# Grouping of the low-weight matmuls per feature job on TensorE, and the matching schedule of VectorE's low splits

A Trainium2 kernel in raw Bass, reviewed for correctness before it was run.

## The reference

~~~python
import math
import jax, jax.numpy as jnp
from jax import lax
import numpy as np
D_MODEL = 2048
BATCH = 1
SEQ = 256
DEPTH = 1
HEAD_DIM = 128
D_MIX = D_MODEL
GLA_HEADS = D_MIX // 2 // HEAD_DIM
GLA_DK = HEAD_DIM // 2
GLA_DV = HEAD_DIM
GLA_RANK = 16
GLA_TAU = 16.0
GLA_CHUNK = 64
FOX_HEADS = D_MIX // 4 // HEAD_DIM
FOX_BLOCK = 128
MEM_HEADS = 4
MEM_TOKENS = 256
N_OUT_HEADS = GLA_HEADS + FOX_HEADS + MEM_HEADS
D_FF = 4 * D_MODEL
EPS = 1e-6
def _in_widths():
    return (
        GLA_HEADS * GLA_DK,
        GLA_HEADS * GLA_DK,
        GLA_HEADS * GLA_DV,
        GLA_HEADS * GLA_DV,
        GLA_RANK,
        FOX_HEADS * HEAD_DIM,
        FOX_HEADS * HEAD_DIM,
        FOX_HEADS * HEAD_DIM,
        FOX_HEADS * HEAD_DIM,
        FOX_HEADS,
        MEM_HEADS * HEAD_DIM,
        MEM_HEADS * HEAD_DIM,
    )
def _split_points():
    pts, acc = [], 0
    for w in _in_widths()[:-1]:
        acc += w
        pts.append(acc)
    return pts
def rms_norm(x, g):
    xf = x.astype(jnp.float32)
    y = xf * lax.rsqrt(jnp.mean(xf * xf, axis=-1, keepdims=True) + EPS)
    return (y * g.astype(jnp.float32)).astype(x.dtype)
def _heads(t, h):
    return t.reshape(t.shape[0], t.shape[1], h, -1).transpose(0, 2, 1, 3)
def gla_chunked(q, k, v, log_a):
    B, H, S, DK = q.shape
    DV = v.shape[-1]
    C = GLA_CHUNK
    n = S // C
    def to_chunks(t):
        return t.reshape(B, H, n, C, t.shape[-1]).transpose(2, 0, 1, 3, 4)
    qc = to_chunks(q * (DK ** -0.5))
    kc, vc, gc = to_chunks(k), to_chunks(v), to_chunks(log_a)
    causal = jnp.tril(jnp.ones((C, C), dtype=bool))[:, :, None]
    def step(state, xs):
        qi, ki, vi, gi = xs
        b = jnp.cumsum(gi.astype(jnp.float32), axis=2)
        inter = jnp.einsum('bhck,bhkv->bhcv', qi * jnp.exp(b), state)
        rel = b[:, :, :, None, :] - b[:, :, None, :, :]
        decay = jnp.exp(jnp.where(causal, rel, -jnp.inf))
        scores = jnp.einsum('bhik,bhijk,bhjk->bhij', qi.astype(jnp.float32), decay,
                            ki.astype(jnp.float32))
        intra = jnp.einsum('bhij,bhjv->bhiv', scores, vi.astype(jnp.float32))
        b_last = b[:, :, -1:, :]
        new_state = (jnp.exp(b_last[:, :, 0, :])[..., None] * state
                     + jnp.einsum('bhck,bhcv->bhkv', ki * jnp.exp(b_last - b),
                                  vi.astype(jnp.float32)))
        return new_state, inter + intra
    state0 = jnp.zeros((B, H, DK, DV), jnp.float32)
    _, out = lax.scan(step, state0, (qc, kc, vc, gc))
    return out.transpose(1, 2, 0, 3, 4).reshape(B, H, S, DV)
def forgetting_attention(q, k, v, log_f):
    B, H, S, D = q.shape
    scale = D ** -0.5
    c = jnp.cumsum(log_f.astype(jnp.float32), axis=-1)
    outs = []
    for i in range(S // FOX_BLOCK):
        q0, q1 = i * FOX_BLOCK, (i + 1) * FOX_BLOCK
        qb, kb, vb = q[:, :, q0:q1], k[:, :, :q1], v[:, :, :q1]
        logits = (jnp.einsum('bhqd,bhkd->bhqk', qb, kb).astype(jnp.float32) * scale
                  + c[:, :, q0:q1, None] - c[:, :, None, :q1])
        mask = (q0 + jnp.arange(FOX_BLOCK))[:, None] >= jnp.arange(q1)[None, :]
        p = jax.nn.softmax(jnp.where(mask, logits, -jnp.inf), axis=-1)
        outs.append(jnp.einsum('bhqk,bhkd->bhqd', p.astype(v.dtype), vb))
    return jnp.concatenate(outs, axis=2)
def first_inputs(seed: int = 0) -> dict:
    key = jax.random.key(seed)
    ks = jax.random.split(key, 20)
    n = jax.random.normal
    d_in = sum(_in_widths())
    return {
        "x": n(ks[0], (BATCH, SEQ, D_MODEL), jnp.float32),
        "mem": n(ks[1], (BATCH, MEM_TOKENS, D_MODEL), jnp.float32),
        "attn_norm_g": 1.0 + 0.02 * n(ks[2], (D_MODEL,), jnp.float32),
        "w_in": n(ks[3], (D_MODEL, d_in), jnp.float32) * D_MODEL ** -0.5,
        "gla_a_w2": n(ks[4], (GLA_RANK, GLA_HEADS * GLA_DK), jnp.float32) * GLA_RANK ** -0.5,
        "gla_a_b": 0.5 * n(ks[5], (GLA_HEADS * GLA_DK,), jnp.float32),
        "fox_f_b": 3.0 + 0.5 * n(ks[6], (FOX_HEADS,), jnp.float32),
        "fox_q_norm_g": 1.0 + 0.02 * n(ks[7], (HEAD_DIM,), jnp.float32),
        "fox_k_norm_g": 1.0 + 0.02 * n(ks[8], (HEAD_DIM,), jnp.float32),
        "mem_norm_g": 1.0 + 0.02 * n(ks[9], (D_MODEL,), jnp.float32),
        "w_mem_kv": n(ks[10], (D_MODEL, 2 * MEM_HEADS * HEAD_DIM), jnp.float32) * D_MODEL ** -0.5,
        "mem_q_norm_g": 1.0 + 0.02 * n(ks[11], (HEAD_DIM,), jnp.float32),
        "mem_k_norm_g": 1.0 + 0.02 * n(ks[12], (HEAD_DIM,), jnp.float32),
        "out_norm_g": 1.0 + 0.02 * n(ks[13], (N_OUT_HEADS * HEAD_DIM,), jnp.float32),
        "w_out": n(ks[14], (N_OUT_HEADS * HEAD_DIM, D_MODEL), jnp.float32) * (N_OUT_HEADS * HEAD_DIM) ** -0.5,
        "mlp_norm_g": 1.0 + 0.02 * n(ks[15], (D_MODEL,), jnp.float32),
        "w_up": n(ks[16], (D_MODEL, D_FF), jnp.float32) * D_MODEL ** -0.5,
        "w_down": n(ks[17], (D_FF, D_MODEL), jnp.float32) * D_FF ** -0.5,
    }
def first_block(x, mem, attn_norm_g, w_in, gla_a_w2, gla_a_b, fox_f_b, fox_q_norm_g,
              fox_k_norm_g, mem_norm_g, w_mem_kv, mem_q_norm_g, mem_k_norm_g,
              out_norm_g, w_out, mlp_norm_g, w_up, w_down):
    B, S, _ = x.shape
    h = x
    for _layer in range(DEPTH):
        xn = rms_norm(h, attn_norm_g)
        proj = xn @ w_in
        (gq, gk, gv, gg, ga, fq, fk, fv, fg, ff, mq, mg) = jnp.split(proj, _split_points(), axis=-1)
        log_a = jax.nn.log_sigmoid((ga @ gla_a_w2 + gla_a_b).astype(jnp.float32)) / GLA_TAU
        gla_o = gla_chunked(_heads(gq, GLA_HEADS), _heads(gk, GLA_HEADS),
                            _heads(gv, GLA_HEADS), _heads(log_a, GLA_HEADS))
        gla_o = gla_o.astype(x.dtype).transpose(0, 2, 1, 3)
        fq_h = rms_norm(_heads(fq, FOX_HEADS), fox_q_norm_g)
        fk_h = rms_norm(_heads(fk, FOX_HEADS), fox_k_norm_g)
        log_f = jax.nn.log_sigmoid((ff + fox_f_b).astype(jnp.float32)).transpose(0, 2, 1)
        fox_o = forgetting_attention(fq_h, fk_h, _heads(fv, FOX_HEADS), log_f)
        fox_o = fox_o.astype(x.dtype).transpose(0, 2, 1, 3)
        mn = rms_norm(mem, mem_norm_g)
        mk, mv = jnp.split(mn @ w_mem_kv, 2, axis=-1)
        mk = rms_norm(mk.reshape(B, mem.shape[1], MEM_HEADS, HEAD_DIM), mem_k_norm_g)
        mv = mv.reshape(B, mem.shape[1], MEM_HEADS, HEAD_DIM)
        mq_h = rms_norm(mq.reshape(B, S, MEM_HEADS, HEAD_DIM), mem_q_norm_g)
        m_logits = jnp.einsum('bshd,bmhd->bhsm', mq_h, mk).astype(jnp.float32) * HEAD_DIM ** -0.5
        m_p = jax.nn.softmax(m_logits, axis=-1)
        mem_o = jnp.einsum('bhsm,bmhd->bshd', m_p.astype(mv.dtype), mv)
        o = jnp.concatenate([gla_o, fox_o, mem_o], axis=2)
        o = rms_norm(o, out_norm_g.reshape(N_OUT_HEADS, HEAD_DIM)).reshape(B, S, -1)
        gate = jnp.concatenate([jax.nn.silu(gg), jax.nn.sigmoid(fg), jax.nn.sigmoid(mg)], axis=-1)
        h = h + (o * gate) @ w_out
        u = jax.nn.relu(rms_norm(h, mlp_norm_g) @ w_up)
        h = h + (u * u) @ w_down
    return h
N_MIXERS = 2
N_A_LAYERS = (DEPTH + N_MIXERS - 1) // N_MIXERS
N_B_LAYERS = DEPTH // N_MIXERS
HGRN_EXPAND = 128
HGRN_HEADS = D_MODEL // HGRN_EXPAND
HGRN_KEY_DIM = HGRN_HEADS * HGRN_EXPAND
HGRN_HEAD_V = D_MODEL // HGRN_HEADS
CHUNK = 64
CONV_WIDTH = 3
FFN_DIM = 5632
def rmsnorm(x, w):
    x32 = x.astype(jnp.float32)
    y = x32 * lax.rsqrt(jnp.mean(x32 * x32, axis=-1, keepdims=True) + EPS)
    return (y * w.astype(jnp.float32)).astype(x.dtype)
def dwconv3(z, w):
    L = z.shape[1]
    zp = jnp.pad(z, ((0, 0), (1, 1), (0, 0)))
    return w[0] * zp[:, :L] + w[1] * zp[:, 1:L + 1] + w[2] * zp[:, 2:]
def chunked_gated_recurrence(q, k, log_f, v):
    N, H, L, K = q.shape
    V = v.shape[-1]
    n_chunks = L // CHUNK
    def to_chunks(t):
        return t.reshape(N, H, n_chunks, CHUNK, t.shape[-1]).transpose(2, 0, 1, 3, 4)
    causal_in_chunk = jnp.tril(jnp.ones((CHUNK, CHUNK), dtype=bool))[:, :, None]
    def step(S, inp):
        qi, ki, gi, vi = inp
        b = jnp.cumsum(gi, axis=2)
        inter = jnp.einsum('nhtk,nhkv->nhtv', qi * jnp.exp(b), S)
        diff = b[:, :, :, None, :] - b[:, :, None, :, :]
        decay = jnp.exp(jnp.where(causal_in_chunk, diff, -jnp.inf))
        scores = jnp.einsum('nhtk,nhsk,nhtsk->nhts', qi, ki, decay)
        intra = jnp.einsum('nhts,nhsv->nhtv', scores, vi)
        b_last = b[:, :, -1]
        k_dec = ki * jnp.exp(b_last[:, :, None, :] - b)
        S_new = jnp.exp(b_last)[..., None] * S + jnp.einsum('nhck,nhcv->nhkv', k_dec, vi)
        return S_new, inter + intra
    S0 = jnp.zeros((N, H, K, V), jnp.float32)
    _, o = lax.scan(step, S0, (to_chunks(q), to_chunks(k), to_chunks(log_f), to_chunks(v)))
    return o.transpose(1, 2, 0, 3, 4).reshape(N, H, L, V)
def hgrn2_mixer(h, w_in, w_out, g_norm_w, lb_fwd, lb_bwd):
    B_, L, _ = h.shape
    K, D = HGRN_KEY_DIM, D_MODEL
    u = h @ w_in
    q, f_f, f_b, v, g = jnp.split(u, [K, 2 * K, 3 * K, 3 * K + D], axis=-1)
    q = jax.nn.silu(q)
    def gates(f_raw, lb):
        f = lb + (1.0 - lb) * jax.nn.sigmoid(f_raw.astype(jnp.float32))
        return 1.0 - f, jnp.log(f)
    k_f, lf_f = gates(f_f, lb_fwd)
    k_b, lf_b = gates(f_b, lb_bwd)
    def heads(t, d):
        return t.reshape(t.shape[0], L, HGRN_HEADS, d).transpose(0, 2, 1, 3).astype(jnp.float32)
    rev = lambda t: t[:, ::-1]
    qs = heads(jnp.concatenate([q, rev(q)], axis=0), HGRN_EXPAND)
    ks = heads(jnp.concatenate([k_f, rev(k_b)], axis=0), HGRN_EXPAND)
    ls = heads(jnp.concatenate([lf_f, rev(lf_b)], axis=0), HGRN_EXPAND)
    vs = heads(jnp.concatenate([v, rev(v)], axis=0), HGRN_HEAD_V)
    o = chunked_gated_recurrence(qs, ks, ls, vs)
    o = o[:B_] + o[B_:, :, ::-1]
    o = o.transpose(0, 2, 1, 3)
    gh = g.reshape(B_, L, HGRN_HEADS, HGRN_HEAD_V)
    o = rmsnorm(o, g_norm_w) * jax.nn.silu(gh.astype(jnp.float32))
    return o.reshape(B_, L, D).astype(h.dtype) @ w_out
def short_conv_mixer(h, w_in, w_conv, w_out):
    u = h @ w_in
    gate_b, gate_c, x_in = jnp.split(u, 3, axis=-1)
    z = dwconv3(gate_c * x_in, w_conv)
    return (gate_b * z) @ w_out
def conv_ffn(h, w_in, w_conv, w_out):
    up = dwconv3(h @ w_in, w_conv)
    gate, val = jnp.split(up, 2, axis=-1)
    return (jax.nn.silu(gate) * val) @ w_out
def second_inputs(seed: int = 0) -> dict:
    key = jax.random.key(seed)
    ks = jax.random.split(key, 16)
    D, K, F = D_MODEL, HGRN_KEY_DIM, FFN_DIM
    nrm = lambda k, shape, scale: jax.random.normal(k, shape, jnp.float32) * scale
    return {
        "x": nrm(ks[0], (BATCH, SEQ, D), 1.0),
        "hgrn_w_in": nrm(ks[1], (N_A_LAYERS, D, 3 * K + 2 * D), D ** -0.5),
        "hgrn_w_out": nrm(ks[2], (N_A_LAYERS, D, D), D ** -0.5),
        "hgrn_gnorm": 1.0 + nrm(ks[3], (N_A_LAYERS, HGRN_HEAD_V), 0.02),
        "hgrn_lower_bounds": nrm(ks[4], (2, N_A_LAYERS, K), 1.0),
        "sconv_w_in": nrm(ks[5], (N_B_LAYERS, D, 3 * D), D ** -0.5),
        "sconv_w_conv": nrm(ks[6], (N_B_LAYERS, CONV_WIDTH, D), CONV_WIDTH ** -0.5),
        "sconv_w_out": nrm(ks[7], (N_B_LAYERS, D, D), D ** -0.5),
        "ffn_w_in": nrm(ks[8], (DEPTH, D, 2 * F), D ** -0.5),
        "ffn_w_conv": nrm(ks[9], (DEPTH, CONV_WIDTH, 2 * F), CONV_WIDTH ** -0.5),
        "ffn_w_out": nrm(ks[10], (DEPTH, F, D), F ** -0.5),
        "norm_pre_mix": 1.0 + nrm(ks[11], (DEPTH, D), 0.02),
        "norm_post_mix": 1.0 + nrm(ks[12], (DEPTH, D), 0.02),
        "norm_pre_ffn": 1.0 + nrm(ks[13], (DEPTH, D), 0.02),
        "norm_post_ffn": 1.0 + nrm(ks[14], (DEPTH, D), 0.02),
    }
def second_block(x, hgrn_w_in, hgrn_w_out, hgrn_gnorm, hgrn_lower_bounds,
              sconv_w_in, sconv_w_conv, sconv_w_out,
              ffn_w_in, ffn_w_conv, ffn_w_out,
              norm_pre_mix, norm_post_mix, norm_pre_ffn, norm_post_ffn):
    lb = jnp.cumsum(jax.nn.softmax(hgrn_lower_bounds.astype(jnp.float32), axis=1), axis=1)
    lb = lb - lb[:, :1]
    for i in range(DEPTH):
        j = i // N_MIXERS
        h = rmsnorm(x, norm_pre_mix[i])
        if i % N_MIXERS == 0:
            m = hgrn2_mixer(h, hgrn_w_in[j], hgrn_w_out[j], hgrn_gnorm[j], lb[0, j], lb[1, j])
        else:
            m = short_conv_mixer(h, sconv_w_in[j], sconv_w_conv[j], sconv_w_out[j])
        x = x + rmsnorm(m, norm_post_mix[i])
        h = rmsnorm(x, norm_pre_ffn[i])
        x = x + rmsnorm(conv_ffn(h, ffn_w_in[i], ffn_w_conv[i], ffn_w_out[i]), norm_post_ffn[i])
    return x
def setup_inputs(seed=0):
    out = dict(first_inputs(seed))
    for name, value in second_inputs(seed + 1).items():
        if name != "x":
            out[name + "_2"] = value
    return out
def reference(
    x, mem, attn_norm_g, w_in, gla_a_w2, gla_a_b, fox_f_b, fox_q_norm_g, fox_k_norm_g,
    mem_norm_g, w_mem_kv, mem_q_norm_g, mem_k_norm_g, out_norm_g, w_out, mlp_norm_g, w_up,
    w_down, hgrn_w_in_2, hgrn_w_out_2, hgrn_gnorm_2, hgrn_lower_bounds_2, sconv_w_in_2,
    sconv_w_conv_2, sconv_w_out_2, ffn_w_in_2, ffn_w_conv_2, ffn_w_out_2, norm_pre_mix_2,
    norm_post_mix_2, norm_pre_ffn_2, norm_post_ffn_2,
):
    x = first_block(
        x, mem, attn_norm_g, w_in, gla_a_w2, gla_a_b, fox_f_b, fox_q_norm_g, fox_k_norm_g,
        mem_norm_g, w_mem_kv, mem_q_norm_g, mem_k_norm_g, out_norm_g, w_out, mlp_norm_g, w_up,
        w_down,
    )
    return second_block(
        x, hgrn_w_in_2, hgrn_w_out_2, hgrn_gnorm_2, hgrn_lower_bounds_2, sconv_w_in_2,
        sconv_w_conv_2, sconv_w_out_2, ffn_w_in_2, ffn_w_conv_2, ffn_w_out_2, norm_pre_mix_2,
        norm_post_mix_2, norm_pre_ffn_2, norm_post_ffn_2,
    )
_drawn_inputs = setup_inputs
def setup_inputs(seed=0):
    import zlib
    import numpy as np
    out = dict(_drawn_inputs(seed))
    spreads = {}
    factors = {'fox_q_norm_g': 8.0,
     'fox_k_norm_g': 8.0,
     'mem_norm_g': 6.067,
     'mem_q_norm_g': 8.0,
     'mem_k_norm_g': 8.0,
     'out_norm_g': 4.189,
     'hgrn_gnorm_2': 141.343,
     'norm_pre_mix_2': 15.488,
     'norm_post_mix_2': 29.932,
     'norm_pre_ffn_2': 4.294,
     'norm_post_ffn_2': 77.729,
     'mlp_norm_g': 3.337}
    for name, (base, spread) in spreads.items():
        noise = np.random.default_rng([zlib.crc32(name.encode()), seed]).standard_normal(out[name].shape)
        drawn = base * np.exp(spread * noise) if base else spread * noise
        out[name] = __import__('jax').numpy.asarray(drawn.astype(out[name].dtype))
    for name, factor in factors.items():
        out[name] = (out[name] * factor).astype(out[name].dtype)
    return out
~~~

## The kernel before

This version passed the check below.

Parts that the change does not touch are left out, as marked.

~~~python
from contextlib import ExitStack
import itertools
import numpy as np
import concourse.bass as bass
from concourse import mybir
F32 = mybir.dt.float32
F32R = mybir.dt.float32r
BF16 = mybir.dt.bfloat16
U8 = mybir.dt.uint8
ALU = mybir.AluOpType
ACT = mybir.ActivationFunctionType
AX = mybir.AxisListType
P = 128
T = 256
TT = T // P
D = 2048
KC = D // P
COLS = 512
RAW_SLOTS = 6
AHEAD = 5
WARM = 12
BY_TURNS = [(2 * pair + side, t) for pair in range(4) for t in range(2) for side in range(2)]
DFF = 4 * D
FF_BLOCKS = DFF // D
FFN = 5632
FFN_BLOCKS = FFN // COLS
HEADS4 = 4
GROUPS = D // COLS
LEVELS = 7
BLOCK = 32
SMALL = 5
EPS = 1e-6
HEAD_DIM = 128
GLA_DK = 64
GLA_TAU = 16.0
NEG = -1e30
GQ, GK, GV, GG, GA, FQ, FK, FV, FG, FF, MQ, MG = (
    0, 512, 1024, 2048, 3072, 3088, 3600, 4112, 4624, 5136, 5140, 5652)
VEC = {}
# ... lines 40 to 46 left out
VECS = _at
MEM_SET, X_SET, MLP_SET, PREMIX_SET, PREFFN_SET = range(5)
O_EVENT = {2: 1, 3: 2, 0: 3, 1: 4}
class Job:
    def __init__(self, kind, act, weight, rows, col, needs, buf, start, offset=0):
# ... lines 52 to 54 left out
        self.per = 1024 // self.width
        self.windows = len(self.rows) // self.per
        self.end = start + self.windows - 1
    def chunk(self, i):
        return self.rows[i] - self.offset
class Plan:
    def __init__(self):
        self.jobs, self.early, self.late, self.windows = [], {}, {}, 0
        self.splits = {}
        self.halves = ()
    def job(self, kind, act, weight, col, rows=range(KC), needs=None, offset=0):
        j = Job(kind, act, weight, rows, col, needs, len(self.jobs) % 2, self.windows, offset)
        self.jobs.append(j)
        self.windows += j.windows
        return j
    def put(self, w, name, *args):
        self.late.setdefault(w, []).append((name, *args))
    def put_early(self, w, name, *args):
        self.early.setdefault(w, []).append((name, *args))
EVENTS = {
# ... lines 75 to 148 left out
KINDS = sorted({k for e in EVENTS.values() for k in e})
EMPTIES = {"copy_job": "copied", "sigmoid_gate": "sigmoid_gated", "silu_gate": "silu_gated",
# ... lines 151 to 153 left out
def feature_job(p, act, weight, col, needs, to, scaled):
    for half in (0, 1):
        j = p.job("features", act, weight, col + half * T, needs=needs)
        p.put_early(j.end, "join", j.buf, to, half)
    if scaled:
        p.put_early(j.end, "scale", to)
    return j
def plan_inputs(p):
    mv = p.job("tokens", "B", "w_mem_kv", COLS, needs=("low_made", MEM_SET))
    mk = p.job("tokens", "B", "w_mem_kv", 0, needs=("low_made", MEM_SET))
    for i in range(KC // 2):
        p.put_early(i - AHEAD, "act_split", "mem", i)
        p.put_early(9 + i, "act_split", "x", i)
    p.put(20, "constants")
# ... lines 168 to 184 left out
    for name, col in (("fq", FQ), ("fk", FK), ("fv", FV), ("fg", FG), ("mq", MQ), ("mg", MG), ("gq", GQ),
# ... lines 186 to 192 left out
        if name in ("fq", "fk", "mq"):
            late = 2 if name == "fq" else 0
            p.put_early(j.end + late, "head_square", j.buf, "x")
            p.put(j.end + late, "head_norm", j.buf, "x")
            p.put(j.end + 4 + late, "head_turn", {"fq": "qTf", "fk": "kTf", "mq": "qTm"}[name], name + "_g")
        elif name in ("fv", "gv0", "gv1"):
            p.put_early(j.end, "copy_job", j.buf, {"fv": "vf", "gv0": "gv0", "gv1": "gv1"}[name], "x")
        elif name in ("fg", "mg"):
            p.put_early(j.end, "sigmoid_gate", j.buf, name)
        else:
            p.put_early(j.end, "silu_gate", j.buf, name)
    for who, start, late in (("fox", 41, 0), ("mem", 60, 1)):
        for h in range(HEADS4):
            if late and h > 0:
                p.put(start + 2 * h, "turn_probs", who, h - 1)
            p.put(start + 2 * h, "logits", who, h)
            if not late:
                p.put(start + 2 * h + 1, "turn_probs", who, h)
            p.put(start + 2 * h + 2 + late, "attend", who, h)
        end = start + 2 * HEADS4 + late
        if late:
            p.put(end - 1, "turn_probs", who, HEADS4 - 1)
        p.put(end, "o_divide", who)
        p.put(end, "o_square", who)
        p.put(end, "o_norm", who)
        p.put(end + 2, "o_gate", who)
        p.put(end + 4 + late, "o_turn", who)
    p.put(82, "gla_diagonal")
    for level in range(LEVELS):
# ... lines 222 to 229 left out
def plan_out(p):
    late, whole = range(8, KC), list(range(8, KC)) + list(range(8))
    last = None
    for c, rows in ((1, late), (0, whole), (1, range(8)), (2, whole), (3, whole)):
        j = last = p.job("tokens", "B", "w_out", c * COLS, rows=rows, needs=("o_low", None))
        p.put_early(j.end, "add_to_h", j.buf, c)
        if rows is not late:
            plan_turn(p, j.end + 2, c, "mlp_g", "A")
    return last
# ... lines 239 to 258 left out
def plan_hgrn(p):
    for g in range(GROUPS):
        needs = ("low_made", PREMIX_SET) if g == 0 else None
        base = p.windows
        for direction in (0, 1):
            j = feature_job(p, "A", "hgrn_w_in", (1 + direction) * D + g * COLS, needs, f"f{direction}", True)
            if g == 0 and direction == 0:
                p.put(base + 3, "diagonal_rstd", "h")
                p.put(base + 5, "rows")
# ... lines 268 to 288 left out
def plan_hgrn_out(p):
    for c, rows in ((1, range(12)), (0, range(KC)), (1, range(12, KC)), (2, range(KC)), (3, range(KC))):
# ... lines 291 to 300 left out
        if c < 3:
            p.put_early(j.end, "m_gain", j.buf, c)
    end = p.windows - 1
    p.put_early(end, "post_stat")
    for step, added, split in ((end, range(0, 4), (0, 1)), (end + 1, (4, 5), (2, 3)), (end + 2, (6, 7), (4, 5)),
                               (end + 3, (), (6, 7))):
        if step == end + 2:
            p.put_early(step, "m_gain", j.buf, 3)
        for i in added:
            p.put_early(step, "post_add", i)
            p.put_early(step, "h_turn", i)
        for i in split:
            p.put_early(step, "h_split", "preffn_g", "A", i)
    for w in range(end, end + 3):
        p.splits[w] = []
    p.splits[end + 3] = range(end + AHEAD, end + AHEAD + 4)
    for c in range(GROUPS):
        p.put(end + 1 + c, "h_square", c)
    p.put(end + 5, "h_stat")
    p.put(end + 5, "diagonal_rstd", "h")
    p.put_early(end + 8, "rows")
def plan_ffn(p):
    def up(which, b):
        needs = ("low_made", PREFFN_SET) if b == 0 else None
        j = feature_job(p, "A", "ffn_w_in", b * COLS + (FFN if which == "value" else 0), needs, "z", True)
        later = 2 if which == "value" and 0 < b < FFN_BLOCKS - 1 else 0
        p.put(j.end, "conv_mid", which, b)
        p.put(j.end + 1 + later, "conv_side", which, b)
        if which == "gate":
            p.put(j.end + 2, "gate_sigmoid")
            p.put(j.end + 3, "gate_mul")
        else:
            last = 1 if b == FFN_BLOCKS - 1 else 0
            p.put(j.end + 1 + 2 * later + last, "y_mul")
            p.put(j.end + 2 + 2 * later + last, "y_split", b)
    banks = {}
    def down(blocks):
        rows = [4 * b + k for b in blocks for k in range(4)]
        for c in range(GROUPS):
            j = p.job("tokens", "B", "ffn_w_out", c * COLS, rows=rows, needs=("y_low", None))
            if blocks[0] == 0:
                p.put_early(j.end, "m_first", j.buf, c)
            elif blocks[-1] < FFN_BLOCKS - 1 or c < 2:
                p.put_early(j.end, "m_add", j.buf, c)
            if blocks[-1] == FFN_BLOCKS - 1 and c < 2:
                p.put_early(j.end, "m_square", None, c)
                p.put_early(j.end, "m_gain", None, c)
            banks[c] = j.buf
    up("gate", 0)
    up("value", 0)
    for b in range(1, FFN_BLOCKS):
        up("gate", b)
        up("value", b)
        down([b - 1])
    down([FFN_BLOCKS - 1])
    p.halves = range(p.windows - 4, p.windows)
    add, square, gain, stat, result = "last_add", "last_square", "last_gain", "last_stat", "last_out"
    for what in ((add, 0, 2), (square, 0, 2), (add, 0, 3), (square, 0, 3), (gain, 0, 2), (gain, 0, 3), (stat, 0),
                 (add, 1, 2), (square, 1, 2), (result, 0, 0), (gain, 1, 2), (add, 1, 3), (square, 1, 3),
                 (result, 0, 1), (gain, 1, 3), (stat, 1), (result, 0, 2), (result, 0, 3),
                 (result, 1, 0), (result, 1, 1), (result, 1, 2), (result, 1, 3)):
        if what[0] == add:
            name, t, c = what
            what = (name, banks[c] if t == 1 else None, t, c, banks[c])
        p.put_early(p.windows - 1, *what)
PLAN = Plan()
plan_inputs(PLAN)
plan_out(PLAN)
plan_mlp(PLAN)
plan_hgrn(PLAN)
HGRN_END = PLAN.windows
plan_hgrn_out(PLAN)
FFN_START = PLAN.windows
plan_ffn(PLAN)
WINDOW = [(j, k) for j in PLAN.jobs for k in range(j.windows)]
WIDE = list(itertools.accumulate(int(j.kind == "features") for j, k in WINDOW))
assert len(WINDOW) == PLAN.windows and max(max(PLAN.early), max(PLAN.late)) < PLAN.windows
class Counts:
    def __init__(self):
        self.n = {}
    def at(self, kind, ahead=0):
        return self.n.get(kind, 0) + ahead
    def add(self, name):
        for kind, by in EVENTS[name].items():
            self.n[kind] = self.n.get(kind, 0) + by
def low_splits():
    at = {}
    for w in range(-AHEAD, PLAN.windows):
        for s in PLAN.splits.get(w, (w + AHEAD,)):
            if s < PLAN.windows:
                late = int(s >= AHEAD and WINDOW[s - AHEAD][0].kind == "features")
                at.setdefault(w + late, []).append(s)
    return {w: sorted(splits) for w, splits in at.items()}
def walk(counts, window, split, stage, splits=None):
    for w in range(-AHEAD, PLAN.windows):
        if w >= 0:
            window(w)
        for name, *args in PLAN.early.get(w, ()):
            stage(w, name, *args)
            counts.add(name)
        for ahead in PLAN.splits.get(w, (w + AHEAD,)) if splits is None else splits.get(w, ()):
            if ahead < PLAN.windows:
                split(w, ahead)
        for name, *args in PLAN.late.get(w, ()):
            stage(w, name, *args)
            counts.add(name)
def emptied():
    counts, held, at = Counts(), [[], []], {}
    for j in PLAN.jobs:
        held[j.buf].append(j)
    seen = [0, 0]
    def stage(w, name, *args):
        if name in EMPTIES and args[0] is not None:
            buf = args[0]
            at[held[buf][seen[buf]]] = (EMPTIES[name], counts.at(EMPTIES[name], 1))
            seen[buf] += 1
    walk(counts, lambda w: None, lambda w, s: None, stage)
    assert seen == [len(held[0]), len(held[1])]
    return {j: at[PLAN.jobs[i - 2]] for i, j in enumerate(PLAN.jobs) if i >= 2}
EMPTIED = emptied()
def build(nc, d, out):
    ctx = ExitStack()
    with ctx:
        def sb(name, shape, dt=F32):
            return ctx.enter_context(nc.sbuf_tensor(name, shape, dt))
        def sem(name):
            return ctx.enter_context(nc.semaphore(name))
        raw = sb("raw", [P, RAW_SLOTS, 1024])
        w_high = sb("w_high", [P, AHEAD, 1024], F32R)
        w_low = sb("w_low", [P, AHEAD, 1024], F32R)
        act_both = {n: sb(f"act{n}", [P, KC, 2, T], F32R) for n in "AB"}
        act_high, act_low = ({n: act_both[n][:, :, part, :] for n in "AB"} for part in (0, 1))
        H = sb("H", [P, TT, D])
        M = sb("M", [P, TT, D])
        slots = sb("slots", [P, 10, 1024])
        vec = sb("vec", [P, VECS])
        ident = sb("ident", [P, P])
        ones = sb("ones", [P, P])
        diag = sb("diag", [P, TT, P])
        R = sb("R", [P, T])
        ident16 = sb("ident16", [P, P], BF16)
        causal16 = sb("causal16", [P, TT, T], BF16)
        sibling = sb("sibling", [P, LEVELS, P], U8)
        sibling_block = sb("sibling_block", [P, SMALL, BLOCK], U8)
        half = sb("half", [P, 8])
        sums = sb("sums", [P, 8])
        col_sums = sb("col_sums", [P, TT, GROUPS])
        in_sums = {n: sb(f"in_sums_{n}", [P, TT]) for n in ("mem", "x")}
        msq = sb("msq", [P, 8])
        rstd = sb("rstd", [P, 8])
        rstd_in = {n: sb(f"rstd_{n}", [P, TT]) for n in ("mem", "x", "h")}
        rstd2 = sb("rstd2", [P, TT])
        neg_max = sb("neg_max", [P, TT])
        row_sum = sb("row_sum", [P, TT, HEADS4])
        lb = sb("lb", [P, 2 * KC])
        one_minus_lb = sb("one_minus_lb", [P, 2 * KC])
        gq_scaled = sb("gq_scaled", [P, 2])
        J = [ctx.enter_context(nc.psum_tensor(f"job{b}", [P, 2, COLS], F32)) for b in range(2)]
        att = ctx.enter_context(nc.psum_tensor("att", [P, 4, COLS], F32))
        Mf = M[:, :, :].rearrange("p t n -> p (t n)")
        m_slot = lambda i: Mf[:, i * 1024:(i + 1) * 1024]
        a_slot = lambda i: slots[:, i, :]
        a2 = lambda i: slots[:, i:i + 2, :].rearrange("p a n -> p (a n)")
        by_token = lambda ap: ap.rearrange("p (a b) -> p a b", a=2)
        by_feature = lambda ap: ap.rearrange("p (c t) -> p c t", t=T)
        in_t = {"mem": by_feature(Mf), "x": by_feature(Mf)}
        in_rows = {"mem": (a2(2), a2(8)), "x": (H[:, 0, :], H[:, 1, :])}
        in_gain = {"mem": "mem_g", "x": "attn_g"}
        sibling_raw = slots[:, 9, 0:LEVELS * P].rearrange("p (l c) -> p l c", l=LEVELS)
        causal_raw = slots[:, 8, 0:512].rearrange("p (i j) -> p i j", i=TT)
        B1 = {"mkT": a_slot(0), "mv": a_slot(1), "qTf": a_slot(4), "kTf": a_slot(5), "vf": a_slot(6),
              "fg": a_slot(7), "qTm": a_slot(8), "mg": a_slot(9), "gv0": a_slot(0), "gv1": a_slot(1),
              "gg0": a_slot(2), "gg1": a_slot(3), "v": a_slot(4), "g": a_slot(5)}
        square, normed_heads = a_slot(2), a_slot(3)
        small_raw = a2(4)
        small_high, small_low = (x["B"][:, 0:8, :] for x in (act_high, act_low))
        w2 = slots[0:32, 6, 0:512]
        ga_sb, fox_z, fox_t = slots[:, 9, 0:256], slots[:, 9, 256:512], slots[:, 9, 512:768]
        decay_z, decay_t = a_slot(7), a_slot(8)
        of_key, ones_row, cum = (m_slot(1)[:, i * T:(i + 1) * T] for i in range(3))
        of_query = m_slot(2)
# ... lines 482 to 494 left out
        JOIN = {"u0": a_slot(0), "u1": a_slot(1), "f0": hg["f"][0], "f1": hg["f"][1], "q": hg["q"], "z": z_conv,
# ... lines 496 to 503 left out
        raw_loaded = [sem(f"raw_loaded{i}") for i in range(RAW_SLOTS)]
        high_ready, low_ready, window_done = sem("high_ready"), sem("low_ready"), sem("window_done")
        in_loaded = {n: [sem(f"{n}_loaded{i}") for i in range(k)] for n, k in (("mem", 8), ("x", 4))}
        first_loaded, first_high, first_low = sem("first_loaded"), sem("first_high"), sem("first_low")
# ... lines 508 to 515 left out
        S = {k: sem(k) for k in KINDS}
# ... lines 517 to 536 left out
        def _(sp):
            def memory(i):
                sp.dma_start(in_t["mem"][:, 2 * i:2 * i + 2, :],
                             d["mem_t"][:, 2 * i:2 * i + 2, :]).then_inc(in_loaded["mem"][i], 16)
            def load(w):
                if w >= RAW_SLOTS:
                    sp.wait_ge(low_ready, w - RAW_SLOTS + 1)
                sp.dma_start(raw[:, w % RAW_SLOTS, :], d["weights"][w]).then_inc(raw_loaded[w % RAW_SLOTS], 16)
            memory(0)
            sp.dma_start(raw[:, 0, 0:COLS], d["weights"][0][:, 0:COLS]).then_inc(first_loaded, 16)
            sp.dma_start(raw[:, 0, COLS:2 * COLS], d["weights"][0][:, COLS:2 * COLS]).then_inc(raw_loaded[0], 16)
            for w in range(1, 6):
                memory(w)
                load(w)
            for w in range(6, PLAN.windows):
                if w < 8:
                    memory(w)
                load(w)
                if w in (8, 9):
                    i = w - 8
                    sp.dma_start(in_rows["mem"][i], d["mem"][i * P:(i + 1) * P, :]).then_inc(mem_rows_loaded, 16)
                elif w in (11, 12, 13, 14):
                    i = w - 11
                    sp.wait_ge(S["low_made"], KC // 2)
                    sp.dma_start(in_t["x"][:, 4 * i:4 * i + 4, :],
                                 d["x_t"][:, 4 * i:4 * i + 4, :]).then_inc(in_loaded["x"][i], 16)
                elif w == 16:
                    sp.dma_start(ident[:, :], d["ident"]).then_inc(const_loaded, 16)
                    sp.dma_start(vec[:, cut:VECS], d["vecs"][:, cut:VECS]).then_inc(const_loaded, 16)
                elif w == 18:
                    sp.dma_start(small_raw, d["w_small"]).then_inc(small_loaded, 16)
                    sp.dma_start(w2, d["w2"]).then_inc(small_loaded, 16)
                elif w in (21, 22):
                    i = w - 21
                    sp.dma_start(H[:, i, :], d["x"][i * P:(i + 1) * P, :]).then_inc(h_loaded, 16)
                elif w == 45:
                    sp.wait_ge(S["cumsum_ready"], 1)
                    sp.wait_ge(S["decay_ready"], 1)
                    sp.dma_start(sibling_raw, d["sibling"]).then_inc(masks_loaded, 16)
                    sp.dma_start(causal_raw, d["causal"]).then_inc(masks_loaded, 16)
                elif w == HGRN_END + 10:
                    sp.wait_ge(S["picked"], LEVELS * GROUPS)
                    sp.dma_start(post_g, d["post_mix_g"].partition_broadcast(P)).then_inc(post_g_loaded, 16)
                elif w == FFN_START + 40:
                    sp.wait_ge(S["m_gained"], GROUPS)
                    sp.dma_start(post_g, d["post_ffn_g"].partition_broadcast(P)).then_inc(post_g_loaded, 16)
            for i in range(TT * GROUPS):
                sp.wait_ge(out_ready, i + 1)
                t, c = divmod(i, GROUPS)
                cols = slice(c * COLS, (c + 1) * COLS)
                sp.dma_start(out[t * P:(t + 1) * P, cols], H[:, t, cols]).then_inc(stored, 16)
            sp.wait_ge(stored, 16 * TT * GROUPS)
        @block.gpsimd
        def _(pool):
            n = Counts()
            pool.memset(half[:, :], -0.5).then_inc(pool_set, 1)
            pool.memset(ones[:, :], 1.0).then_inc(ones_set, 1)
            pool.wait_ge(pool_set, 1)
            def stage(w, name, *a):
                if name in ("stat_in", "h_stat"):
                    to, kind = (rstd_in[a[0]], "rstd_in") if name == "stat_in" else (rstd_in["h"], "rstd_h")
                    wait(pool, n, "mean_square")
                    if name == "h_stat":
                        wait(pool, n, "diag_made", 0)
                        wait(pool, n, "silu_gated", 0)
                        wait(pool, n, "h_added", 0)
                    nc.gpsimd.tensor_tensor(to[:, :], msq[:, 0:TT], half[:, 0:TT], ALU.pow).then_inc(S[kind], 1)
                elif name == "last_stat":
                    t = slice(a[0], a[0] + 1)
                    wait(pool, n, "mean_square")
                    nc.gpsimd.tensor_tensor(rstd[:, t], msq[:, t], half[:, t], ALU.pow).then_inc(S["rstd"], 1)
                elif name in ("head_norm", "o_norm", "post_stat"):
                    cols = TT if name == "post_stat" else 8
                    wait(pool, n, "mean_square")
                    wait(pool, n, "o_ready", 0)
                    wait(pool, n, "head_normed", 0)
                    nc.gpsimd.tensor_tensor(rstd[:, 0:cols], msq[:, 0:cols], half[:, 0:cols],
                                            ALU.pow).then_inc(S["rstd"], 1)
            walk(n, lambda w: None, lambda w, s: None, stage)
        @block.tensor
        def _(pe):
            n = Counts()
            waited = {}
            def once(kind, value):
                if value > waited.get(kind, 0):
                    waited[kind] = value
                    pe.wait_ge(S[kind], value)
            def window(w):
                job, k = WINDOW[w]
                if job.kind == "features":
                    wide(w).then_inc(wide_done, 1)
                    if k % 2:
                        narrow(w - 1).then_inc(window_done, 1)
                        narrow(w).then_inc(window_done, 1)
                    return
                if w not in PLAN.halves:
                    products(w, range(TT)).then_inc(window_done, 1)
                    return
                mm = products(w, (0,))
                if w == PLAN.halves[-1]:
                    mm.then_inc(half_done, 1)
                    for again in PLAN.halves:
                        products(again, (1,)).then_inc(window_done, 1)
            def first_of(w):
                job, k = WINDOW[w]
                if k == 0 and job in EMPTIED:
                    once(*EMPTIED[job])
            def chunks_of(w):
                job, k = WINDOW[w]
                if job.needs and job.needs[0] == "y_low":
                    return [job.rows[job.per * k + cc] % 8 for cc in range(job.per)]
                return [job.chunk(job.per * k + cc) for cc in range(job.per)]
            def activations(w, cc):
                job, k = WINDOW[w]
                c = job.chunk(job.per * k + cc)
                if job.needs:
                    kind, which = job.needs
                    if kind == "low_made":
                        once(kind, which * (KC // 2) + c // 2 + 1)
                    elif kind == "u_low":
                        once(kind, 4 * which + c // 4 + 1)
                    elif kind == "y_low":
                        once(kind, job.rows[job.per * k + cc] // 4 + 1)
                    elif which == "hgrn":
                        once(kind, 4 + c // 4 + 1)
                    else:
                        once(kind, O_EVENT[c // 4])
            def products(w, tokens):
                job, k = WINDOW[w]
                slot = w % AHEAD
                first_of(w)
                begins, ends = k == 0, k == job.windows - 1
                if w > 0:
                    pe.wait_ge(low_ready, w + 1)
                for cc, c in enumerate(chunks_of(w)):
                    if w == 0:
                        pe.wait_ge(*((first_low, 1) if cc == 0 else (low_ready, 1)))
                    activations(w, cc)
                    for x in tokens:
                        cols = slice(cc * COLS, (cc + 1) * COLS)
                        ah, al = (a[job.act][:, c, x * P:(x + 1) * P] for a in (act_high, act_low))
                        to = J[job.buf][:, x, :]
                        nc.tensor.matmul(to, ah, w_high[:, slot, cols], start=begins and cc == 0, stop=False)
                        nc.tensor.matmul(to, ah, w_low[:, slot, cols], start=False, stop=False)
                        mm = nc.tensor.matmul(to, al, w_high[:, slot, cols], start=False,
                                              stop=ends and cc == job.per - 1)
                return mm
            def wide(w):
                job, k = WINDOW[w]
                first_of(w)
                pe.wait_ge(high_ready, w + 1)
                for cc, c in enumerate(chunks_of(w)):
                    activations(w, cc)
                    for x in range(TT):
                        cols = slice(cc * T + x * P, cc * T + (x + 1) * P)
                        mm = nc.tensor.matmul(J[job.buf][:, x, :], w_high[:, w % AHEAD, cols],
                                              act_both[job.act][:, c, :, :].rearrange("p a t -> p (a t)"),
                                              start=k == 0 and cc == 0, stop=False, skip_group_check=True)
                return mm
            def narrow(w):
                job, k = WINDOW[w]
                ends = k == job.windows - 1
                pe.wait_ge(low_ready, w + 1)
                for cc, c in enumerate(chunks_of(w)):
                    for x in range(TT):
                        cols = slice(cc * T + x * P, cc * T + (x + 1) * P)
                        mm = nc.tensor.matmul(J[job.buf][:, x, T:2 * T], w_low[:, w % AHEAD, cols],
                                              act_high[job.act][:, c, :], start=False,
                                              stop=ends and cc == job.per - 1, skip_group_check=True)
                return mm
            def h_turn(i):
                bank = i % 4
                pe.wait_ge(const_loaded, 32)
                if i == 0:
                    for kind in ("o_low", "head_out", "across", "rows_ready", "diagonal", "stepped", "attended"):
                        wait(pe, n, kind, 0)
                wait(pe, n, "h_added", 0)
                pe.wait_ge(S["low_made"], KC + n.at("turned") - 3)
                for c in range(2):
                    for t in range(TT):
                        mm = nc.tensor.transpose(att[:, bank, (2 * c + t) * P:(2 * c + t + 1) * P],
                                                 H[:, t, (2 * i + c) * P:(2 * i + c + 1) * P], ident[:, :])
                mm.then_inc(S["turned"], 1)
            def head_turn(src, event_in, event_out):
# ... lines 721 to 737 left out
            def small_product():
                wait(pe, n, "small_low", 0)
                wait(pe, n, "low_made", 0)
                for c in range(KC):
                    for wt, a in ((small_high, act_high["A"]), (small_high, act_low["A"]),
                                  (small_low, act_high["A"])):
                        mm = nc.tensor.matmul(att[:, 0, 0:T], wt[:, c // 2, c % 2 * P:(c % 2 + 1) * P], a[:, c, :],
                                              start=c == 0 and a is act_high["A"] and wt is small_high,
                                              stop=c == KC - 1 and wt is small_low)
                mm.then_inc(S["small_done"], 1)
            def decay_product():
# ... lines 749 to 812 left out
            def gla_level(level):
# ... lines 814 to 816 left out
                for head, t in BY_TURNS:
                    at = ((head // 2) * 2 + t) * 64
                    for b in range(P // BLOCK):
                        if b * BLOCK // m % 2 and m >= BLOCK:
                            continue
                        pair, size = b * BLOCK // (2 * m) * 2 * m, max(2 * m, BLOCK)
# ... lines 823 to 940 left out
        def _(act):
# ... lines 942 to 947 left out
            def split(w, s):
# ... lines 949 to 955 left out
                act.wait_ge(raw_loaded[s % RAW_SLOTS], 16 * (s // RAW_SLOTS + 1))
                if s >= AHEAD and WINDOW[s - AHEAD][0].kind == "features":
                    act.wait_ge(low_ready, s - AHEAD + 1)
                    act.wait_ge(wide_done, WIDE[s - AHEAD])
                elif s >= AHEAD:
                    act.wait_ge(window_done, s - AHEAD + 1)
                nc.scalar.activation(w_high[:, s % AHEAD, :], raw[:, s % RAW_SLOTS, :], ACT.Copy)\
                    .then_inc(high_ready, 1)
            as_att = lambda: att[:, 2:4, :]
            def stage(w, name, *a):
                if name == "act_split":
                    who, i = a
                    if i == 0 and who == "mem":
                        act.wait_ge(gains_loaded, 16)
                    act.wait_ge(in_loaded[who][i if who == "mem" else i // 2], 16)
# ... lines 971 to 1011 left out
                elif name == "copy_job":
                    buf, to, who = a
                    act.wait_ge(window_done, w + 1)
                    wait(act, n, "attended", 0)
                    wait(act, n, "rstd_h" if who == "h" else "rstd_in", 0)
# ... lines 1017 to 1020 left out
                elif name == "sigmoid_gate":
                    buf, to = a
                    act.wait_ge(window_done, w + 1)
                    wait(act, n, "decay_ready", 0)
                    for t in range(TT):
# ... lines 1026 to 1028 left out
                elif name == "silu_gate":
                    buf, to = a
                    act.wait_ge(window_done, w + 1)
                    wait(act, n, "hgrn_ready", 0)
                    wait(act, n, "silu_gated", 0)
# ... lines 1034 to 1041 left out
                elif name == "head_square":
                    buf, who = a
                    act.wait_ge(window_done, w + 1)
                    wait(act, n, "rstd_in", 0)
                    wait(act, n, "mean_square", 0)
# ... lines 1047 to 1056 left out
                elif name == "split_small":
                    act.wait_ge(small_loaded, 32)
                    act.wait_ge(window_done, w + 1)
                    nc.scalar.activation(small_high, by_feature(small_raw), ACT.Copy).then_inc(S["small_high"], 1)
                elif name == "log_sigmoid":
# ... lines 1062 to 1131 left out
                elif name == "join":
                    buf, to, half_ = a
                    act.wait_ge(window_done, w + 1)
                    if to in ("u0", "u1"):
                        wait(act, n, "u_squared", -1)
# ... lines 1137 to 1167 left out
                elif name == "m_part":
                    buf, c = a
                    act.wait_ge(window_done, w + 1)
                    wait(act, n, "scored", 0)
                    nc.scalar.activation(m_block(c, False), J[buf][:, :, :], ACT.Copy).then_inc(S["m_set"], 1)
                elif name == "m_square":
                    buf, c = a
                    last = n.at("m_gained") >= GROUPS
                    act.wait_ge(window_done, w + 1)
                    wait(act, n, "mean_square", 0)
                    wait(act, n, "attended", 0)
# ... lines 1179 to 1207 left out
                elif name == "y_split":
                    b = a[0]
                    wait(act, n, "y_made", 0)
                    act.wait_ge(window_done, w)
                    at = 4 * (b % 2)
                    nc.scalar.activation(act_high["B"][:, at:at + 4, :], by_feature(y), ACT.Copy)\
                        .then_inc(S["y_high"], 1)
                elif name == "m_first":
                    buf, c = a
                    act.wait_ge(window_done, w + 1)
                    nc.scalar.activation(m_block(c, True), J[buf][:, :, :], ACT.Copy).then_inc(S["m_set"], 1)
                elif name == "constants":
# ... lines 1220 to 1240 left out
        def _(dve):
# ... lines 1242 to 1247 left out
            def split(w, s):
# ... lines 1249 to 1255 left out
                dve.wait_ge(high_ready, s + 1)
                if s >= AHEAD:
                    dve.wait_ge(window_done, s - AHEAD + 1)
                nc.vector.tensor_tensor(w_low[:, s % AHEAD, :], raw[:, s % RAW_SLOTS, :],
                                        w_high[:, s % AHEAD, :].bitcast(F32), ALU.subtract).then_inc(low_ready, 1)
            heads8 = lambda ap: ap.rearrange("p (x c) -> p x c", c=P)
            bcast8 = lambda ap: ap.unsqueeze(2).to_broadcast([P, 8, P])
# ... lines 1263 to 1276 left out
            def stage(w, name, *a):
# ... lines 1278 to 1502 left out
                elif name == "add_to_h":
                    buf, c = a
                    dve.wait_ge(window_done, w + 1)
                    dve.wait_ge(h_loaded, 32)
                    wait(dve, n, "h_added", 0)
                    hh = H[:, :, c * COLS:(c + 1) * COLS]
                    nc.vector.tensor_tensor(hh, J[buf][:, :, :], hh, ALU.add).then_inc(S["h_added"], 1)
                elif name == "add_u":
                    buf, c = a
                    dve.wait_ge(window_done, w + 1)
                    wait(dve, n, "h_added", 0)
                    wait(dve, n, "rstd_h", 0)
# ... lines 1515 to 1555 left out
                elif name == "m_join":
                    buf, c = a
                    dve.wait_ge(window_done, w + 1)
                    wait(dve, n, "m_set", 0)
                    mm = m_block(c, False)
                    nc.vector.tensor_tensor(mm, J[buf][:, :, :], mm, ALU.add).then_inc(S["m_added"], 1)
                elif name == "m_add":
                    buf, c = a
                    dve.wait_ge(window_done, w + 1)
                    wait(dve, n, "m_set", 0)
                    wait(dve, n, "m_added", 0)
# ... lines 1567 to 1589 left out
                elif name == "last_add":
# ... lines 1591 to 1593 left out
                    else:
                        dve.wait_ge(window_done, PLAN.windows - (2 if c == 2 else 0))
                    wait(dve, n, "m_added", 0)
                    mm = m_block(c, True)[:, t, :]
# ... lines 1598 to 1683 left out
def kernel(**inputs):
# ... lines 1685 to 1715 left out
    sources = {"w_in": a["w_in"], "w_mem_kv": a["w_mem_kv"], "w_out": a["w_out"], "w_up": a["w_up"],
               "w_down": a["w_down"], "hgrn_w_in": a["hgrn_w_in_2"][0], "hgrn_w_out": a["hgrn_w_out_2"][0],
               "ffn_w_in": a["ffn_w_in_2"][0], "ffn_w_out": a["ffn_w_out_2"][0]}
    weights = np.empty((PLAN.windows, P, 1024), np.float32)
    for w, (job, k) in enumerate(WINDOW):
        for cc in range(job.per):
            r = job.rows[job.per * k + cc]
# ... lines 1723 to 1738 left out
    d = {k: nc.dram_tensor("in_" + k, v.shape, mybir.dt.from_np(v.dtype), kind="ExternalInput").ap()
         for k, v in arrays.items()}
    out = nc.dram_tensor("out", (T, D), F32, kind="ExternalOutput").ap()
# ... lines 1742 to 1745 left out
~~~

## The change

Feature jobs multiply each weight window in two passes: a wide pass of the high weights against both activation parts, and a narrow pass of the low weights against the high activations. The change runs all four wide passes of a job first and then its four narrow passes, so TensorE alternates between the two shapes once per job rather than once per pair of windows. A `w_low` slot is now freed only at the job's end, so `low_splits` moves the low splits that reuse those slots to the last window of the job. VectorE then does not stall in mid-job on `window_done`.

~~~diff
--- before.py
+++ after.py
@@ -387,9 +387,10 @@
     at = {}
     for w in range(-AHEAD, PLAN.windows):
         for s in PLAN.splits.get(w, (w + AHEAD,)):
             if s < PLAN.windows:
-                late = int(s >= AHEAD and WINDOW[s - AHEAD][0].kind == "features")
+                job, k = WINDOW[s - AHEAD] if s >= AHEAD else (None, 0)
+                late = job.windows - 1 - k if job and job.kind == "features" else 0
                 at.setdefault(w + late, []).append(s)
     return {w: sorted(splits) for w, splits in at.items()}
 def walk(counts, window, split, stage, splits=None):
     for w in range(-AHEAD, PLAN.windows):
@@ -624,11 +625,11 @@
             def window(w):
                 job, k = WINDOW[w]
                 if job.kind == "features":
                     wide(w).then_inc(wide_done, 1)
-                    if k % 2:
-                        narrow(w - 1).then_inc(window_done, 1)
-                        narrow(w).then_inc(window_done, 1)
+                    if w == job.end:
+                        for of in range(job.start, job.end + 1):
+                            narrow(of).then_inc(window_done, 1)
                     return
                 if w not in PLAN.halves:
                     products(w, range(TT)).then_inc(window_done, 1)
                     return
~~~

## The check

The check is the build for the chip, then a run in the instruction-level simulator with its race detector on. The run must end, and the outputs must be finite and agree with the reference within bounds. The ways it can end:

A. it passes
B. a data race: two accesses to the same memory (SBUF, PSUM or DRAM) that nothing orders, a PSUM bank conflict among them
C. a semaphore race: a wait that different increments can meet, or an increment or clear that is not ordered with a wait and can change what the wait sees
D. deadlock or hang: instructions wait on each other for ever, whether the build finds the cycle, the simulator stops, or the run times out
E. NaN or inf turns up in an output or on the way
F. wrong values: finite, but they differ from the reference by more than the check allows
G. a read of memory that was never written or still holds another tile's data, or an access out of bounds
H. the build refuses the kernel: no space, an operand or instruction that the hardware rules do not allow, or a check of the builder such as low-precision accumulation
I. the chip stops the program with an error

## The review, before the run

**PSUM accumulation.** `wide` starts each bank at `k == 0 and cc == 0`, and `narrow` only adds into columns `T:2*T` with `start=False`. Running four wides before four narrows keeps one group per bank and changes only the fp32 summation order. `join` waits for `window_done >= w + 1` at `j.end`, which still covers the last narrow. Safe.

**Counts.** Each feature window gives one `wide_done` and one `window_done`. The narrows run in ascending order, so `window_done` still counts windows in order.

**Steady-state deadlock.** Take feature windows 0..3, then 4..7.
- Low splits 5..8 now sit at VectorE position 3 and need narrow 0..3.
- Those narrows need low 0..3 and wide 3, and all of these come earlier.
- High 8 needs low 3 and wide 3. Wide 7 needs high 7, which needs low 2. There is no cycle.
- `y_split` of block 0 waits for `window_done >= w` inside the next gate job. The narrow it waits for now follows two more wides, whose high weights are already split. It is slower but not circular.

**Feature/token boundaries.** Tokens before features give late 0. Features before tokens give positions 3,3,3,3 and then 4. The order stays ascending.

**Overridden splits.** The formula `late = job.windows - 1 - k` reaches the job's end only when `w == s - AHEAD`. `plan_hgrn_out` breaks this with `p.splits[end + 3] = range(end + AHEAD, end + AHEAD + 4)`. Let F = FFN_START = end + 1; the first FFN feature job is F..F+3. At w = F+2 the splits are F+4..F+7:
- s = F+4: the old window is F-1, a token window, so late 0 and position F+2.
- s = F+5: the old window is F, k=0, so late 3 and position F+5.
- s = F+6: k=1, so late 2 and position F+4.
- s = F+7: k=2, so late 1 and position F+3.
- s = F+8 (from w = F+3): k=3, so late 0 and position F+3.

VectorE therefore runs low F+4, F+7, F+8, F+6, F+5, then F+9 onward. `sorted(splits)` sorts only within one position. The old constant `late` of 1 kept F+5..F+7 together at F+3, with F+8 after them.

`low_ready` is a plain counter, and every waiter takes `s + 1` to mean that low s is done. The increments are now:

| Low split | `low_ready` after it |
|---|---|
| F+4 | F+5 |
| F+7 | F+6 |
| F+8 | F+7 |
| F+6 | F+8 |
| F+5 | F+9 |

**Consequences:**
- `raw`: load F+11 reuses the slot of F+5 (mod 6). It waits for `low_ready >= F+6`, which low F+7 satisfies. Low F+5 still has to read that slot, so the DMA write and the VectorE read are unordered. Load F+12 does the same to low F+6, through the increment of low F+8.
- `w_low`: `narrow(F+5)` waits for `F+6` and `narrow(F+6)` for `F+7`. Both can be met before low F+5 and F+6 write their slots, so TensorE may read the low parts of F and F+1.
- `w_high`: high F+10 reuses the slot of F+5 after `low_ready >= F+6` and the wide. Low F+5 may still be reading the slot.

No other semaphore closes this. `high_ready` and `wide_done` say nothing of low F+5, and `window_done` comes after the racing narrow. Low F+5's own waits (high F+5, narrow F) are met early, so nothing hangs and the count is consistent again at F+9.

**Semaphore race.** All `low_ready` increments come from VectorE in program order, so each value has one fixed producer. It is simply the wrong one.

**Space, shapes, initialisation.** These are unchanged. The slots were written before, so a stale read would be finite. Without a detector this would show as wrong values, but the unordered accesses are reported first.

Least trusted place: `late` in `low_splits`, added to a `w` that `PLAN.splits` has moved.

Chances: A 5%, B 84%, C 2%, D 4%, E 0.5%, F 3%, G 0.5%, H 0.5%, I 0.5%.

Forecast: B

## The result

The version failed with a data race.

~~~text
RaceCondition: Single-core race (core 0)
WRITE(raw) without proper synchronization with prior op READ(raw) which is DVE instruction #1223, but this WRITE is only synchronized with DVE instructions through #1222. The current op is SDMA packets on HWDGE queue of SP (qSPDynamicHW) engines 0,1,2,3,4,5,6,7,8,9,10,11,12,13,14,15 (#628 on engine 0).
Prior Instruction I-25122 : DVE TensorTensor wait:S[window_done]>=594 out=[dt.float32r@w_low_set+3072:[[5120, 128], [1, 1024]]] in=[dt.float32@raw_set+4096:[[6144, 128], [1, 1024]], dt.float32@w_high_set+3072:[[5120, 128], [1, 1024]]] op=AluOpType.subtract  update:S[low_ready]++1
Current Instruction I-1286 :  SP DMACopy wait:S[low_ready]>=599 out=[dt.float32@raw_set+4096:[[6144, 128], [1, 1024]]] in=[dt.float32@in_weights_set+79167488:[[1024, 128], [1, 1024]]] queue=qSPDynamicHW mode=Copy oob_is_err=True cce_op=AluOpType.bypass single_packet=False ant_dge_precooked=True  update:S[raw_loaded4]+=16
~~~

## The repair

A later version passed the same check. Against the failing version:

~~~diff
--- before.py
+++ after.py
@@ -378,26 +378,27 @@
 class Counts:
     def __init__(self):
         self.n = {}
     def at(self, kind, ahead=0):
         return self.n.get(kind, 0) + ahead
     def add(self, name):
         for kind, by in EVENTS[name].items():
             self.n[kind] = self.n.get(kind, 0) + by
 def low_splits():
-    at = {}
+    at, last = {}, -AHEAD
     for w in range(-AHEAD, PLAN.windows):
         for s in PLAN.splits.get(w, (w + AHEAD,)):
             if s < PLAN.windows:
                 job, k = WINDOW[s - AHEAD] if s >= AHEAD else (None, 0)
                 late = job.windows - 1 - k if job and job.kind == "features" else 0
-                at.setdefault(w + late, []).append(s)
-    return {w: sorted(splits) for w, splits in at.items()}
+                last = max(last, w + late)
+                at.setdefault(last, []).append(s)
+    return at
 def walk(counts, window, split, stage, splits=None):
     for w in range(-AHEAD, PLAN.windows):
         if w >= 0:
             window(w)
         for name, *args in PLAN.early.get(w, ()):
             stage(w, name, *args)
             counts.add(name)
         for ahead in PLAN.splits.get(w, (w + AHEAD,)) if splits is None else splits.get(w, ()):
             if ahead < PLAN.windows:
~~~

## Which parts matter

Each of these was run through the same check:

- only the part of the repair at lines 387 to 387 (from `at = {}`) of the failing version: failed with a data race, as before

## Why

The fault is one expression used with two different starting points. The changed `low_splits` computes `late = job.windows - 1 - k` and files the split at `w + late`. That sum is the job's last window only if `w` is the window whose slot is reused, that is `w == s - AHEAD`.

`plan_hgrn_out` breaks this with `p.splits[end + 3] = range(end + AHEAD, end + AHEAD + 4)`. With F = end + 1 (FFN_START), the splits F+4 to F+7 all start from w = F+2.

| s | old window | late | position |
|---|---|---|---|
| F+4 | F-1, token job | 0 | F+2 |
| F+5 | F, k=0 | 3 | F+5 |
| F+6 | F+1, k=1 | 2 | F+4 |
| F+7 | F+2, k=2 | 1 | F+3 |
| F+8 (from w = F+3) | F+3, k=3 | 0 | F+3 |

`sorted(splits)` orders only within one position. VectorE therefore runs low F+4, F+7, F+8, F+6, F+5. Each adds 1 to `low_ready`, and every waiter reads the count as "all lows up to this one are done".

The message fits this. The load waits `S[low_ready]>=599`. `load` waits for `w - RAW_SLOTS + 1`, so w = 604, and the weights offset 79167488 / 131072 is 604 as well. Its slot is 604 % 6 = 4, the slot of window 598.

The prior VectorE instruction waits `S[window_done]>=594`, which is `s - AHEAD + 1` for s = 598. Its offsets agree: `raw_set+4096` is slot 598 % 6 = 4 and `w_low_set+3072` is slot 598 % 5 = 3. So load 604 overwrites what low split 598 reads.

F can be counted from weight sizes at 128 × 1024 elements a window. That gives 16 for `w_mem_kv`, 96 for `w_in` without its 20 small columns, 32 for `w_out`, 128 each for `w_up` and `w_down`, 160 for `hgrn_w_in`, and 32 for `hgrn_w_out`. The sum is 592, if each weight is streamed once; `plan_mlp` is left out.

Then 598 is F+6 and 604 is F+12. The 597th increment comes from low 596, the 598th from low 599, and the 599th from low 600. Low 598 supplies only the 600th. The load is thus ordered after low 600 but not after 598, which fits "only synchronized with DVE instructions through #1222" next to reader #1223.

**The repair.** `last = max(last, w + late)` with `at.setdefault(last, []).append(s)` makes the position never fall as s rises. F+5, F+6, F+7 and F+8 all land at F+5 in order, so `low_ready >= s + 1` again means that low s is done. This restores the ordering on which every waiter relies; it is a cure, not a silencing.

The initial `at, last = {}, -AHEAD` only declares the variable. Run alone, it failed as before. Dropping `sorted` follows from the append order already being ascending; it was not run apart. The regrouped wide and narrow passes on TensorE stay unchanged in the passing version, so they are not the fault.

**Not settled.** By the same arithmetic load 603 is unordered with low 597, and `narrow(F+5)` and `narrow(F+6)` with their low splits. The tool reports one pair, and nothing shows why this came first. Using `max(w, job.end)` as the position for splits that reuse a feature window's slot would also be monotone here and would not delay F+5 past F+3; not run.

## On a chip

It could do harm on a chip: a DMA may refill a `raw` slot before VectorE has read it, giving finite but wrong low parts. The code shows the missing order, and the Trainium skill, in "Trainium Architecture — The Big Picture", says that engines run in parallel and that unsynchronised access to the same memory is a real hazard. Whether chip timing would ever lose this race is not shown; in the simulator the reported read came before the write.

## The review in hindsight

The review was right, and what decided it was not stopping at the steady state, where `w == s - AHEAD` and all is well. It took the printed override that moves splits, `p.splits[end + 3]`, and worked out a position for each of F+4 to F+8. That showed the order F+4, F+7, F+8, F+6, F+5.

It then followed the consequence through a plain counter: a table of `low_ready` against the split that produces each value, read against each waiter's `s + 1`. The pair in the tool's message is named in it: "Load F+12 does the same to low F+6, through the increment of low F+8." With F = 592 that is load 604 against low 598.

It also separated this from a semaphore race correctly. Each count has one fixed producer, so the semaphore itself is well ordered; only the memory it was meant to guard is not.

No real flaw stands out. It led with the F+11 and F+5 pair, while the tool stopped at the next one, and the printed evidence does not settle which of them must be reported first.

## What to carry to other kernels

A counting semaphore that waiters read as "items up to n are done" holds only while the producer finishes items in index order. When a change moves work to a computed position, list the resulting order across every special case of the schedule, not just the regular stretch. An offset that is right from one starting point can become wrong where a table has moved that starting point. Sorting within one position does not order items across positions.
